# A change to a kernel

A Trainium2 kernel in raw Bass. Each change is traced through the code before it is run; then its result is given, and at the end why.

## The inputs

From the reference program:

~~~python
D_MODEL = 1024
BATCH = 1
SEQ = 256
DEPTH = 1
DEC_BATCH = 8
DEC_SEQ = 4
PAST_LEN = 1024
PAGE_SIZE = 128
SSD_HEADS = 16
SSD_HEAD_DIM = 64
SSD_INNER = SSD_HEADS * SSD_HEAD_DIM
SSD_GROUPS = 2
SSD_STATE = 128
SSD_CONV = 4
SSD_CHUNK = 128
CONV_DIM = SSD_INNER + 2 * SSD_GROUPS * SSD_STATE
ATT_HEADS = 8
ATT_HEAD_DIM = 64
ATT_WIDTH = ATT_HEADS * ATT_HEAD_DIM
DILATED_PATTERNS = ((128, 1), (512, 4), (2048, 16))
MAX_WINDOW = 2048
ATT_BLOCK = 128
MIX_WIDTH = SSD_INNER + ATT_WIDTH
IN_WIDTH = SSD_INNER + CONV_DIM + SSD_HEADS + 3 * ATT_WIDTH
N_EXPERTS = 32
TOP_K = 4
D_EXPERT = D_MODEL
SWIGLU_LIMIT = 7.0
SWIGLU_ALPHA = 1.702
MOE_BLOCK = 128
NORM_EPS = 1e-5
kernel_name = 'hymba_ssd_dilated_swa_moe_step'
_drawn_inputs = setup_inputs
def setup_inputs(seed: int = 0) -> dict:
    key = jax.random.key(seed)
    ks = jax.random.split(key, 24)
    f32 = jnp.float32
    buf = min(MAX_WINDOW, PAST_LEN)
    def nrm(k, shape, scale):
        return scale * jax.random.normal(k, shape, f32)
    dt0 = jnp.exp(jax.random.uniform(ks[7], (DEPTH, SSD_HEADS), f32, math.log(1e-3), math.log(1e-1)))
    return {
        'x_prompt': nrm(ks[0], (BATCH, SEQ, D_MODEL), 1.0),
        'x_sample': nrm(ks[1], (DEC_BATCH, DEC_SEQ, D_MODEL), 1.0),
        'state_conv': nrm(ks[2], (DEPTH, DEC_BATCH, SSD_CONV - 1, CONV_DIM), 1.0),
        'state_ssm': nrm(ks[3], (DEPTH, DEC_BATCH, SSD_HEADS, SSD_HEAD_DIM, SSD_STATE), 0.5),
        'cache_win_k': nrm(ks[4], (DEPTH, DEC_BATCH, buf, ATT_HEADS, ATT_HEAD_DIM), 1.0),
        'cache_win_v': nrm(ks[5], (DEPTH, DEC_BATCH, buf, ATT_HEADS, ATT_HEAD_DIM), 1.0),
        'norm_mix': 1.0 + nrm(ks[6], (DEPTH, D_MODEL), 0.02),
        'w_in': nrm(ks[8], (DEPTH, D_MODEL, IN_WIDTH), D_MODEL ** -0.5),
        'conv_w': nrm(ks[9], (DEPTH, SSD_CONV, CONV_DIM), SSD_CONV ** -0.5),
        'conv_b': nrm(ks[10], (DEPTH, CONV_DIM), 0.02),
        'dt_bias': dt0 + jnp.log(-jnp.expm1(-dt0)),
        'a_log': jnp.log(jax.random.uniform(ks[11], (DEPTH, SSD_HEADS), f32, 1.0, 16.0)),
        'd_skip': 1.0 + nrm(ks[12], (DEPTH, SSD_HEADS), 0.1),
        'ssd_norm': 1.0 + nrm(ks[13], (DEPTH, SSD_INNER), 0.02),
        'att_norm': 1.0 + nrm(ks[14], (DEPTH, ATT_WIDTH), 0.02),
        'w_out': nrm(ks[15], (DEPTH, MIX_WIDTH, D_MODEL), MIX_WIDTH ** -0.5),
        'norm_ffn': 1.0 + nrm(ks[16], (DEPTH, D_MODEL), 0.02),
        'router_w': nrm(ks[17], (DEPTH, D_MODEL, N_EXPERTS), D_MODEL ** -0.5),
        'router_b': nrm(ks[18], (DEPTH, N_EXPERTS), 0.01),
        'w1': nrm(ks[19], (DEPTH, N_EXPERTS, D_MODEL, 2 * D_EXPERT), D_MODEL ** -0.5),
        'b1': nrm(ks[20], (DEPTH, N_EXPERTS, 2 * D_EXPERT), 0.01),
        'w2': nrm(ks[21], (DEPTH, N_EXPERTS, D_EXPERT, D_MODEL), D_EXPERT ** -0.5),
        'b2': nrm(ks[22], (DEPTH, N_EXPERTS, D_MODEL), 0.01),
        'norm_final': 1.0 + nrm(ks[23], (D_MODEL,), 0.02),
    }
def setup_inputs(seed=0):
    import zlib
    import numpy as np
    out = dict(_drawn_inputs(seed))
    spreads = {}
    factors = {'b1': 8.0, 'b2': 8.0, 'norm_final': 2.903}
    for name, (base, spread) in spreads.items():
        noise = np.random.default_rng([zlib.crc32(name.encode()), seed]).standard_normal(out[name].shape)
        drawn = base * np.exp(spread * noise) if base else spread * noise
        out[name] = __import__('jax').numpy.asarray(drawn.astype(out[name].dtype))
    for name, factor in factors.items():
        out[name] = (out[name] * factor).astype(out[name].dtype)
    return out
~~~

## The kernel

This version passes the check below. Parts that the changes do not touch are left out, as marked.

~~~python
from contextlib import ExitStack
import numpy as np
import concourse.bass as bass
from concourse import mybir
F32 = mybir.dt.float32
BF16 = mybir.dt.bfloat16
I32 = mybir.dt.int32
U32 = mybir.dt.uint32
ALU = mybir.AluOpType
ACT = mybir.ActivationFunctionType
AX_X = mybir.AxisListType.X
P = 128
D = 1024
KT = D // P
SEQ = 256
DB, DT = 8, 4
NS = DB * DT
TOK = SEQ + NS
ROWS = [P, P, NS]
PAST = 1024
H, HP, N = 16, 64, 128
# ... lines 22 to 24 left out
CD = SSD + 2 * G * N
CT = CD // P
AH, AE = 8, 64
AW = AH * AE
MIX = SSD + AW
IN_W = SSD + CD + H + 3 * AW
NE, TOPK = 32, 4
# ... lines 32 to 36 left out
C = 64
MAX_PASS = -(-TOK // C)
SLOT = 2048
# ... lines 40 to 50 left out
XP = 3 + SEQ + DB * (3 + DT)
XS0 = 3 + SEQ
XC = XP - 3
def shape_constants():
    parts, at, pos = [], {}, 0
    def put(name, a):
        nonlocal pos
        a = np.asarray(a, np.float32)
        full = np.zeros((P, a.shape[1]), np.float32)
        full[:a.shape[0]] = a
        parts.append(full)
        at[name] = (pos, a.shape[1])
# ... lines 63 to 72 stand in the diff
    put("le_s", (s[:, None] <= s[None, :]) & same)
    put("gt_s", (s[:, None] > s[None, :]) & same)
    put("same_s", same)
    put("expert", np.tile(np.arange(NE), (P, 1)))
    put("expert_row", (r[:, None] % NE) == (np.arange(NE + 2) % NE)[None, :])
    put("thresholds", np.tile(C * np.arange(1, MAX_PASS), (P, 1)))
# ... lines 79 to 81 left out
    put("seq_cols", np.tile(((s[None, :] // DT) == np.arange(DB)[:, None]).reshape(1, -1), (P, 1)))
# ... lines 83 to 100 left out
    consts = np.concatenate(parts, 1)
# ... lines 102 to 107 left out
CONSTS, CONST_AT, BIAS_OLD, BIAS_PROMPT = shape_constants()
def mixer_steps():
    steps, nat = [], 0
    def proj(n):
        steps.append(("proj", n))
    def back(last, most=1):
# ... lines 114 to 161 left out
    steps.extend(("pv", t) for t in range(4, 8))
    steps.extend([("pv_new", 0), ("p_trans", 0), ("p_score", 1)])
    back(25)
    proj(28)
    steps.extend([("gather_o", 0), ("p_out", 0), ("p_trans", 1), ("p_score", 2)])
    back(27)
# ... lines 168 to 176 stand in the diff
    back(29)
    steps.extend([("p_out", 3), ("p_trans", 4), ("p_score", 5)])
    steps.extend(("pv", t) for t in range(12, 16))
    steps.append(("pv_new", 1))
    back(NT)
    steps.extend([("p_out", 4), ("p_trans", 5), ("p_score", 6), ("gather_o", 1)])
# ... lines 183 to 191 left out
def ring_items():
    items = [("w_in", i) for i in range(0, 8, 2)]
    for b in range(DB):
# ... lines 195 to 202 stand in the diff
TILE_ORDER = (0, 2, 1)
ITEM_AT = {item: n for n, item in enumerate(ITEMS)}
def hymba_step(nc, a, o):
    ctx = ExitStack()
    with ctx:
        sems = {}
        def sem(name):
            if name not in sems:
                sems[name] = ctx.enter_context(nc.semaphore(name))
            return sems[name]
# ... lines 213 to 215 left out
        ps = ctx.enter_context(nc.psum_tensor("ps", [P, 8, 512], F32))
# ... lines 217 to 223 left out
        def d3(ap, b):
            return ap.rearrange("p (a b) -> p a b", b=b)
        def d4(ap, b, c):
            return ap.rearrange("p (a b c) -> p a b c", b=b, c=c)
        consts = take(CONSTS.shape[1])
        def const(name, rows=P):
            start, n = CONST_AT[name]
            return consts[0:rows, start:start + n]
        ident = const("ident")
        h = d3(take(3 * D), D)
# ... lines 234 to 239 stand in the diff
        xbcP = d3(r_xbcP, XP)
        y = d3(sub(r_xbcP, 0, 3 * SSD), SSD)
        r_xbcT = take(CT * TOK)
        xbcT = d3(r_xbcT, TOK)
        mixT = d3(r_xbcT, TOK)
        r_qk = take(2 * 4 * TOK)
# ... lines 246 to 255 left out
        cw = d3(take(CT * 29), 29)
        w_dt = d3(take(KT * H), H)
        w_router = d3(take(KT * NE), NE)
        vecs = take(28)
        bvec = take(80)
        stat = take(64)
# ... lines 262 to 264 left out
        rows_small = take(128 + 80)
# ... lines 266 to 279 left out
        rows29 = r_Pb[:, 0:CD]
# ... lines 281 to 286 left out
        state = work[:, 0:DB * 8 * N].rearrange("p (b j n) -> p b j n", b=DB, j=8)
# ... lines 288 to 303 left out
        max4 = r_small[:, 16:24]
        head_max = r_small[0:4, 32:64]
        head_rows = rows_small[0:4, 0:P]
# ... lines 307 to 341 left out
        def same(c):
# ... lines 343 to 348 stand in the diff
        def slot(n):
            return ring[:, n * SLOT:(n + 1) * SLOT]
        def mix_used(eng, n):
            kind, i = ITEMS[n][0], ITEMS[n][1]
            if kind == "w_in":
# ... lines 354 to 390 left out
        def wait_nat_out(eng, i):
            if i in NAT_ON_DVE:
                eng.wait_ge(sem("nat_out_dve"), NAT_ON_DVE.index(i) + 1)
            else:
                eng.wait_ge(sem("nat_out_act"), NAT_ON_ACT.index(i) + 1)
        UT = [n for n in NAT if TILES[n][0] in "vz"]
        zeroed = sem("zeroed")
        @block.sync
# ... lines 399 to 415 stand in the diff
                s = n % MIX_RING
# ... lines 417 to 426 stand in the diff
                    for q in range(DB):
# ... lines 428 to 434 stand in the diff
                if n >= MIX_RING:
                    mix_used(sp, n - MIX_RING)
                if item[0] == "w_in":
                    c0 = TILES[item[1]][2]
                    dst, src = d3(slot(s), 2 * P), w_in[:, :, c0:c0 + 2 * P]
                elif item[0] == "w_out":
                    dst, src = d3(slot(s), D), w_out[:, 2 * item[1]:2 * item[1] + 2, :]
                elif item[0] == "k":
                    dst, src = slot(s), a["cache_win_k"][0, item[1]].rearrange("(p k) h e -> p (k h e)", k=8)[:, SLOT * item[2]:SLOT * item[2] + SLOT]
                else:
                    grp, t = item[1] // 8, item[1] % 8
                    dst, src = d3(slot(s), AW), a["cache_win_v"][0, 4 * grp:4 * grp + 4, t * P:t * P + P].rearrange("b p h e -> p b (h e)")
                sp.dma_start(dst, src).then_inc(sem(f"slot_full{s}"), 16)
# ... lines 448 to 456 left out
            def expert_loads(e, it):
                for j in range(RING):
                    s = moe_slot(j)
                    sp.wait_ge(sem("expert_slot_used"), it * RING + (j + 1))
                    if j < KT:
                        dst, src = slot(s), w1[bass.ds(e, 1), j].rearrange("e p c -> p (e c)")
                    else:
                        k2 = 2 * (j - KT)
                        dst, src = d3(slot(s), D), w2[bass.ds(e, 1), :, k2:k2 + 2].rearrange("e p k c -> p (e k) c")
# ... lines 466 to 483 left out
        def _(pool):
            nc.gpsimd.memset(xbcP[:, :, 0:3], 0.0).then_inc(zeroed, 1)
# ... lines 486 to 498 stand in the diff
            pool.wait_ge(sem("conv_out_ps"), 3)
            for i in range(8, 18):
                wait_nat_out(pool, i)
            for c in range(3):
# ... lines 503 to 510 stand in the diff
            for i in range(18, len(NAT)):
# ... lines 512 to 528 left out
            for c in range(3):
                n = ROWS[c]
                for hb in range(4):
# ... lines 532 to 538 stand in the diff
                    nc.gpsimd.memset(Xd[0], 0.0).then_inc(sem("pad_zero"), 1)
                    pool.wait_ge(sem("pad_zero"), 2)
                nc.gpsimd.tensor_tensor(d3(Xd[c % 2][0:n], HP), d3(xs[0:n, c, :], HP), ex[c % 2][0:n, 0:16].unsqueeze(2).broadcast_to([n, H, HP]),
                                        ALU.mult).then_inc(sem("Xd_ready"), 1)
            for g in range(G):
                nc.gpsimd.tensor_tensor(d3(CTm[g], NS), xbcT[:, 10 + g, SEQ:TOK].unsqueeze(1).broadcast_to([P, DB, NS]),
                                        d3(const("seq_cols"), NS), ALU.mult).then_inc(sem("CTm_ready"), 1)
            pool.wait_ge(sem("fin_out"), 16)
            nc.gpsimd.tensor_copy(d3(dAx[0:NS], HP), dA[0:NS, 32:48].unsqueeze(2).broadcast_to([NS, H, HP])).then_inc(sem("dAx_ready"), 1)
            for g in range(G):
                nc.gpsimd.tensor_tensor(Bm[0:NS, g], Bn[0:NS, 2, g * N:(g + 1) * N].unsqueeze(1).broadcast_to([NS, DB, N]),
                                        const("seq_of", NS).unsqueeze(2).broadcast_to([NS, DB, N]), ALU.mult).then_inc(sem("Bm_ready"), 1)
# ... lines 551 to 559 left out
            nc.gpsimd.memset(rt[:, 0:820], 0.0).then_inc(zeroed, 1)
# ... lines 561 to 575 left out
            pool.wait_ge(b1_parts, 5)
# ... lines 577 to 584 stand in the diff
        @block.scalar
        def _(act):
            def square_sums(i):
                n = ROWS[i]
                nc.scalar.activation(xn[0:n, i, :], h[0:n, i, :], ACT.Square, scale=D ** -0.5, accum_out=stat[0:n, i:i + 1]).then_inc(sem("ss_ready"), 1)
# ... lines 590 to 598 stand in the diff
                square_sums(c)
                act.wait_ge(sem("ss_ready"), s + 4)
                nc.scalar.activation(stat[0:n, 16 + c:17 + c], stat[0:n, c:c + 1], ACT.Sqrt, bias=stat[0:n, 60:61]).then_inc(sem("rt_ready"), 1)
            def normed_tile(c, s):
                n = ROWS[c]
                act.wait_ge(sem("rstd_ready"), s + 2)
                nc.scalar.activation(xn[0:n, c, :], h[0:n, c, :], ACT.Copy, scale=stat[0:n, 20 + c:21 + c]).then_inc(sem("xn_ready"), 1)
            def gate_exp(c, s):
# ... lines 607 to 623 stand in the diff
            nc.scalar.activation(bvec[:, 16:32], bvec[:, 16:32], ACT.Exp).then_inc(sem("ea_ready"), 1)
            for kind, i in STEPS:
                if kind == "proj" and i % 2 == 0:
                    what, j, _ = TILES[i]
                    act.wait_ge(sem("proj_ps"), i // 2 + 1)
                    src = ps[:, i % 2, 0:TOK]
                    if what == "q":
                        nc.scalar.activation(qT[:, j, :], src, ACT.Copy, scale=AE ** -0.5).then_inc(sem("proj_out_act"), 1)
                    elif what == "k":
                        nc.scalar.activation(kT[:, j, :], src, ACT.Copy).then_inc(sem("proj_out_act"), 1)
                    elif what == "x":
                        nc.scalar.activation(xbcP[:, j, 3:XS0], src[:, 0:SEQ], ACT.Copy)
                        nc.scalar.activation(d3(xbcP[:, j, XS0:XP], 7)[:, :, 3:7], d3(src[:, SEQ:TOK], DT), ACT.Copy).then_inc(sem("proj_out_act"), 1)
                    else:
                        u = UT.index(i)
                        if u >= 3:
                            act.wait_ge(sem("nat_ps"), NAT.index(UT[u - 3]) + 1)
                        nc.scalar.activation(utmp[:, u % 3, :], src, ACT.Copy).then_inc(sem("proj_out_act"), 1)
                elif kind == "silu":
                    act.wait_ge(sem("conv_ready"), i + 1)
                    src = conv_t[:, i % 2, :]
                    nc.scalar.activation(xbcT[:, i, 0:SEQ], src[:, 0:SEQ], ACT.Silu)
                    nc.scalar.activation(d3(xbcT[:, i, SEQ:TOK], DT), d3(src[:, SEQ:XC], 7)[:, :, 3:7], ACT.Silu).then_inc(sem("silu_ready"), 1)
                elif kind == "nat" and i in NAT_ON_ACT:
# ... lines 648 to 653 left out
                        act.wait_ge(sem("score_ps"), DB)
                    nc.scalar.activation(dst[:, 0:2, j * P:(j + 1) * P], d3(ps[:, 2, 0:2 * P], P), ACT.Copy)
                    nc.scalar.activation(dst[0:NS, 2, j * P:(j + 1) * P], ps[0:NS, 2, 2 * P:3 * P], ACT.Copy).then_inc(sem("nat_out_act"), 1)
# ... lines 657 to 659 left out
                elif kind == "ptrans":
# ... lines 661 to 665 left out
                    nc.scalar.activation(d3(Pb[0:NS, i, 2 * P:2 * P + 32], 8), d3(ps[0:NS, bank, 2 * P:3 * P], 32)[:, :, 0:8], ACT.Copy).then_inc(sem("PT_ready"), 1)
                elif kind == "dt":
                    act.wait_ge(sem("dt_dve"), 1)
                    nc.scalar.activation(dts[:, 144:192], dts[:, 96:144], ACT.Exp, scale=-1.0).then_inc(sem("dt_act"), 1)
                    act.wait_ge(sem("dt_dve"), 2)
                    nc.scalar.activation(dts[:, 192:240], dts[:, 96:144], ACT.Ln).then_inc(sem("dt_act"), 1)
# ... lines 672 to 678 stand in the diff
                    nc.scalar.activation(Pp[:, i % 2, 0:P], Pp[:, i % 2, 0:P], ACT.Exp, bias=stat2(i, 0), accum_out=stat2(i, 2))
                    nc.scalar.activation(Pp[:, i % 2, P:3 * P], Pp[:, i % 2, P:3 * P], ACT.Exp, bias=stat2(i, 1), accum_out=stat2(i, 3)).then_inc(sem("pp_exp"), 1)
                elif kind == "p_trans":
                    act.wait_ge(sem("ppT_ps"), i + 1)
                    nc.scalar.activation(PTp[:, i % 2, :], ps[:, 6, 0:3 * P], ACT.Copy).then_inc(sem("ppT_act"), 1)
            def chunk_sums(c):
                n = ROWS[c]
                act.wait_ge(sem("yz_ready"), c + 1)
                for g in range(G):
                    if 2 * c + g:
                        act.wait_ge(sem("y_sums"), 2 * c + g)
                    nc.scalar.activation(squares[0:n], y[0:n, c, 512 * g:512 * g + 512], ACT.Square, scale=512 ** -0.5,
                                         accum_out=stat[0:n, 2 * c + g:2 * c + g + 1]).then_inc(sem("y_sums"), 1)
# ... lines 692 to 761 left out
            with act.Fori(0, npass) as p:
                with act.Fori(0, PAIRS) as pair:
                    pt = p * PAIRS + pair
                    for u in range(2):
# ... lines 766 to 775 left out
                        for half in range(2):
                            nc.scalar.activation(ysb[C * u:C * u + C, 512 * half:512 * half + 512],
                                                 ps[C * half:C * half + C, 4, :], ACT.Copy).then_inc(sem("ysb_ready"), 1)
# ... lines 779 to 784 left out
        def _(dve):
            chain = [0]
            def link(ins):
                chain[0] += 1
                ins.then_inc(sem("dve_link"), 1)
                dve.wait_ge(sem("dve_link"), chain[0])
            def both(bank):
                return ps[:, bank:bank + 2, :].rearrange("p a b -> p (a b)")
            def row_scales(call):
                count = 5 if call else 1
# ... lines 795 to 825 stand in the diff
                    dve.wait_ge(sem("w_used"), i // 2 + 1)
# ... lines 827 to 832 stand in the diff
                        nc.vector.tensor_copy(xbcP[:, j, 3:XS0], src[:, 0:SEQ])
                        nc.vector.tensor_copy(d3(xbcP[:, j, XS0:XP], 7)[:, :, 3:7], d3(src[:, SEQ:TOK], DT)).then_inc(sem("proj_out_dve"), 1)
                    else:
                        u = UT.index(i)
                        if u >= 3:
                            dve.wait_ge(sem("nat_ps"), NAT.index(UT[u - 3]) + 1)
                        nc.vector.tensor_copy(utmp[:, u % 3, :], src).then_inc(sem("proj_out_dve"), 1)
# ... lines 840 to 853 left out
                        dve.wait_ge(sem("score_ps"), i)
# ... lines 855 to 861 left out
                elif kind == "conv":
# ... lines 863 to 867 left out
                    for k in range(1, CONV):
                        ins = nc.vector.scalar_tensor_tensor(t, xbcP[:, i, k:k + XC], cw[:, i, 24 + k:25 + k], t, ALU.mult, ALU.add)
                        if k < CONV - 1:
                            link(ins)
                    ins.then_inc(sem("conv_ready"), 1)
# ... lines 873 to 878 left out
                elif kind == "kscore":
                    dve.wait_ge(sem("score_ps"), i + 1)
# ... lines 881 to 886 left out
                    if i % 4 == 3:
# ... lines 888 to 898 stand in the diff
                    nc.vector.reciprocal(rsum[:, i:i + 1], ps[:, 3 + i, P + 8:P + 9]).then_inc(sem("rsum_ready"), 1)
                elif kind == "pv_new":
                    dve.wait_ge(sem("pv_ps"), i + 1)
                    nc.vector.scalar_tensor_tensor(d3(OVm, AE), d3(ps[:, 3, :], AE), rsum[:, i:i + 1], const("head_of").unsqueeze(2).broadcast_to([P, AH, AE]),
# ... lines 903 to 910 left out
                elif kind == "dt":
                    raw, dt, dA = dts[:, 240:288], dts[:, 0:48], dts[:, 48:96]
                    u1, e1, ln1 = dts[:, 96:144], dts[:, 144:192], dts[:, 192:240]
                    dve.wait_ge(zeroed, 2)
# ... lines 915 to 933 left out
                elif kind == "p_score":
# ... lines 935 to 942 left out
                    nc.vector.tensor_tensor_reduce(Pp[:, i % 2, 0:P], ps[:, bank, 0:P], bias_p[:, i, P:2 * P], 1.0, NEG,
                                                   ALU.add, ALU.max, stat[:, 24:25]).then_inc(sem("pmax"), 1)
                    nc.vector.tensor_tensor_reduce(Pp[:, i % 2, P:3 * P], ps[:, bank, P:3 * P], bias_p[:, i, :], 1.0, NEG,
                                                   ALU.add, ALU.max, stat[:, 25:26]).then_inc(sem("pmax"), 1)
                    dve.wait_ge(sem("pmax"), 2 * i + 2)
                    link(nc.vector.tensor_scalar(stat2(i, 0), stat[:, 24:25], -1.0, None, ALU.mult))
                    nc.vector.tensor_scalar(stat2(i, 1), stat[:, 25:26], -1.0, None, ALU.mult).then_inc(sem("ps_biased"), 1)
                elif kind == "p_out" and i % 4 == 3:
# ... lines 951 to 954 left out
                    nc.vector.tensor_tensor(att[:, 0:2, 256 * g:256 * g + 256].rearrange("p c (q e) -> p c q e", q=4), ps[:, 7, :].rearrange("p (c q e) -> p c q e", c=2, q=4),
                                            sums.unsqueeze(3).broadcast_to([P, 2, 4, AE]), ALU.mult).then_inc(sem("att_prompt_out"), 1)
            dve.wait_ge(sem("att_prompt_out"), 2)
            dve.wait_ge(sem("att_s"), 2)
            for i in range(3):
# ... lines 960 to 966 stand in the diff
                if c:
# ... lines 968 to 970 left out
                link(nc.vector.tensor_tensor(d3(GM, P)[0:n, :, 0:n], d3(ps[:, 0, 0:2 * P], P)[0:n, :, 0:n],
# ... lines 972 to 975 left out
            def weights(batch):
# ... lines 977 to 981 left out
                nc.vector.tensor_tensor(d3(Mb[batch % 2], P)[0:n, :, 0:n], d3(Lb[batch % 2], P)[0:n, :, 0:n],
                                        GM[0:n, (hb // 2) * P:(hb // 2) * P + n].unsqueeze(1).broadcast_to([n, 4, n]),
# ... lines 984 to 990 stand in the diff
                    src = ps[0:n, 6 + g, :] if c == 1 else ps[NS * g:NS * g + NS, 6, :]
                    nc.vector.tensor_tensor(d3(tmp1[0:n, 512 * g:512 * g + 512], HP), d3(src, HP),
                                            ex[c % 2][0:n, 16 + 8 * g:24 + 8 * g].unsqueeze(2).broadcast_to([n, 8, HP]), ALU.mult).then_inc(sem("yo_out"), 1)
                dve.wait_ge(sem("yo_out"), 2 * c)
# ... lines 995 to 1001 stand in the diff
            for batch in range(12):
# ... lines 1003 to 1071 left out
                dve.wait_ge(sem("xnT_ps"), KT + turn)
                n, kk = (NS, 8) if c == 2 else (P, 4)
                nc.vector.tensor_tensor(xnT[:, 4 * half:4 * half + kk, cols(c)], d3(ps[:, XT_BANK[c, half], 0:kk * n], n),
                                        vecs[:, 8 + 4 * half:8 + 4 * half + kk].unsqueeze(2).broadcast_to([P, kk, n]), ALU.mult).then_inc(sem("xnT_dve"), 1)
# ... lines 1076 to 1078 left out
                nc.vector.reciprocal(stat[0:n, 20 + c:21 + c], stat[0:n, 16 + c:17 + c]).then_inc(sem("rstd_ready"), 1)
            def choose(c, s):
                n = ROWS[c]
                dve.wait_ge(sem("rstd_ready"), s + 2)
# ... lines 1083 to 1211 left out
            row_scales(2)
            dve.wait_ge(sem("b1_in"), 80)
            for i in range(3):
                n = ROWS[i]
# ... lines 1216 to 1240 stand in the diff
                    wait_nat_out(pe, turn[1])
                elif turn[0] == "conv_out":
# ... lines 1243 to 1245 left out
            for kind, i in STEPS:
                if kind == "proj":
                    item = ("w_in", i - i % 2)
                    if i % 2 == 0:
                        mix_full(pe, item)
# ... lines 1251 to 1259 stand in the diff
                    if what == "x":
                        pe.wait_ge(sem("silu_ready"), j + 1)
                        src = xbcT[:, j, :]
                    else:
                        wait_proj_out(pe, n)
                        src = kT[:, j, :] if what == "k" else utmp[:, UT.index(n) % 3, :]
# ... lines 1266 to 1270 left out
                elif kind == "qrep":
                    pe.wait_ge(zeroed, 4)
# ... lines 1273 to 1283 left out
                elif kind == "kscore":
# ... lines 1285 to 1292 left out
                            last = nc.tensor.matmul(ps[32 * j:32 * j + 32, 4 + i % 2, 0:288], Qz[:, 4 * j + m, i, :], kTb[:, 4 * j + m, :], start=(m == 0), stop=(m == 3))
# ... lines 1294 to 1303 stand in the diff
                        pe.wait_ge(sem("PT_ready"), i - 1)
                    bank = 6 + i % 2
                    for half in range(2):
                        nc.tensor.transpose(ps[:, bank, P * half:P * half + P], Pb[:, i, P * half:P * half + P], ident)
                    nc.tensor.transpose(ps[0:NS, bank, 2 * P:3 * P], Pb[:, i, 2 * P:2 * P + NS], ident).then_inc(sem("ptrans_ps"), 1)
# ... lines 1309 to 1404 left out
            def diagonal(batch):
# ... lines 1406 to 1412 stand in the diff
                    hd = 4 * (batch % 4) + u
# ... lines 1414 to 1453 left out
            pe.wait_ge(sem("states_in"), 16 * DB)
# ... lines 1455 to 1484 left out
            def mix_turn(c, q):
                turn = [t for t in MIX_TURNS if t[:2] == (c, q)][0]
                n = ROWS[c]
                for k in range(4 * q, 12 if c == 2 else 4 * q + 4):
                    src = y[0:n, c, k * P:(k + 1) * P] if k < 8 else att[0:n, c, (k - 8) * P:(k - 7) * P]
# ... lines 1490 to 1512 left out
            def h_turn(c, half):
# ... lines 1514 to 1516 left out
                last.then_inc(sem("xnT_ps"), 1)
# ... lines 1518 to 1523 left out
            def prefix(c, s):
                n = ROWS[c]
                pe.wait_ge(sem("mask_ready"), s + 1)
                for d in TILE_ORDER[:s]:
                    m = ROWS[d]
                    nc.tensor.matmul(ps[0:n, PREFIX_BANK[c], 0:NE], const("ones", m)[:, 0:n], mask[0:m, d, :], start=(d == TILE_ORDER[0]), stop=False)
# ... lines 1530 to 1536 stand in the diff
                    if s == 2:
# ... lines 1538 to 1569 left out
            wait_mixT(pe, 1, 1)
# ... lines 1571 to 1595 stand in the diff
                n = ROWS[c]
                last = nc.tensor.matmul(ps[0:1, 1, 0:NE], const("ones", n)[:, 0:1], mask[0:n, c, :], start=(c == 0), stop=(c == 2))
# ... lines 1598 to 1712 left out
~~~

## The check

Each version is built for the chip and then run in the instruction-level simulator with its race detector on. The run must end, and the outputs must be finite and agree with the reference within bounds. A version can fail by a data race, a semaphore race, a deadlock, NaN or inf, wrong values, a read of memory that it has not written, or a refusal by the build. The simulator fills memory that was never written with NaN and refuses most reads of bytes that still belong to an earlier tile.

## Change 1, to the kernel above

~~~diff
--- before.py
+++ after.py
@@ -63,10 +63,10 @@
         pos += a.shape[1]
     r = np.arange(P)
     put("ident", np.eye(P))
+    put("ones", np.ones((P, P)))
     put("le", r[:, None] <= r[None, :])
     put("gt", r[:, None] > r[None, :])
     put("lt", r[:, None] < r[None, :])
-    put("ones", np.ones((P, P)))
     put("slot", np.tile(r % C + 1, (P, 1)))
     s = np.arange(NS)
     same = (s[:, None] // DT) == (s[None, :] // DT)
@@ -168,9 +168,9 @@
     proj(29)
     back(27)
     steps.extend([("p_out", 1), ("p_trans", 2), ("p_score", 3)])
+    steps.extend(("pv", t) for t in range(8, 12))
     back(27)
     proj(30)
-    steps.extend(("pv", t) for t in range(8, 12))
     steps.extend([("p_out", 2), ("p_trans", 3), ("p_score", 4)])
     back(29)
     proj(31)
@@ -195,8 +195,6 @@
         items += [("k", b, 0), ("k", b, 1), ("w_in", 8 + 2 * b)]
     for i in range(4):
         items += [("w_in", 24 + 2 * i)] + [("v", 4 * i + t) for t in range(4)]
-    items.remove(("w_in", 30))
-    items.insert(items.index(("v", 9)), ("w_in", 30))
     return items + [("w_out", i) for i in range(MIX // P // 2 - 1)]
 ITEMS = ring_items()
 LAST_W_OUT = MIX // P // 2 - 1
@@ -234,6 +232,8 @@
         r_xn = take(3 * D)
         xn = d3(r_xn, D)
         xs = xn
+        rstd_rows = [xn[0:ROWS[c], c, 0:P] for c in range(3)]
+        rstd_cols = xn[:, 1, 512:512 + TOK]
         r_xnT = take(KT * TOK)
         xnT = d3(r_xnT, TOK)
         r_xbcP = take(CT * XP)
@@ -343,6 +343,7 @@
             return const("ones") if c < 2 else const("same_s", NS)
         def cols(c):
             return slice(P * c, P * c + ROWS[c])
+        FIRST_BANK = (2, 3, 4, 6)
         def stat2(hd, which):
             return st4[:, 8 * which + hd:8 * which + hd + 1]
         block = ctx.enter_context(nc.Block())
@@ -399,17 +400,7 @@
         def _(sp):
             sp.dma_start(h[:, 0:2, :], a["x_prompt"][0].rearrange("(i p) d -> p i d", p=P)).then_inc(sem("x_in"), 16)
             sp.dma_start(h[0:NS, 2, :], a["x_sample"].rearrange("b t d -> (b t) d")).then_inc(sem("x_in"), 16)
-            sp.dma_start(consts, a["consts"]).then_inc(sem("const_in"), 16)
-            sp.dma_start(rows_small[0:8, 0:P], a["norm_mix"][0].rearrange("(k p) -> k p", p=P)).then_inc(sem("vec_in"), 16)
-            sp.dma_start(rows_small[8:16, 0:P], a["norm_ffn"][0].rearrange("(k p) -> k p", p=P)).then_inc(sem("vec_in"), 16)
-            sp.dma_start(rows_small[16:24, 0:P], a["ssd_norm"][0].rearrange("(k p) -> k p", p=P)).then_inc(sem("vec_in"), 16)
-            sp.dma_start(rows_small[24:28, 0:P], a["att_norm"][0].rearrange("(k p) -> k p", p=P)).then_inc(sem("vec_in"), 16)
-            for i, name in enumerate(("dt_bias", "a_log", "d_skip")):
-                sp.dma_start(rows_small[0:1, P + 16 * i:P + 16 * i + 16], a[name]).then_inc(sem("vec_in"), 16)
-            sp.dma_start(rows_small[0:1, P + 48:P + 80], a["router_b"]).then_inc(sem("vec_in"), 16)
-            sp.dma_start(rows29[0:24, :], a["state_conv"][0].rearrange("b t c -> (b t) c")).then_inc(sem("rows_in"), 16)
-            sp.dma_start(rows29[24:28, :], a["conv_w"][0]).then_inc(sem("rows_in"), 16)
-            sp.dma_start(rows29[28:29, :], a["conv_b"]).then_inc(sem("rows_in"), 16)
+            sp.dma_start(consts[:, 2 * P:], a["consts"][:, 2 * P:]).then_inc(sem("const_in"), 16)
             w_in = a["w_in"][0].rearrange("(k p) c -> p k c", p=P)
             w_out = a["w_out"][0].rearrange("(k p) c -> p k c", p=P)
             for n, item in enumerate(ITEMS):
@@ -417,10 +408,6 @@
                 if n == MIX_RING:
                     sp.dma_start(w_dt, a["w_in"][0].rearrange("(k p) c -> p k c", p=P)[:, :, DT0:DT0 + H]).then_inc(sem("small_w_in"), 16)
                     sp.dma_start(w_router, a["router_w"][0].rearrange("(k p) c -> p k c", p=P)).then_inc(sem("small_w_in"), 16)
-                if item == ("w_in", 26):
-                    sp.wait_ge(sem("score_ps"), DB)
-                    for b in range(4):
-                        sp.dma_start(state[:, b], a["state_ssm"][0, b].rearrange("(j h) p n -> (h p) j n", j=8)).then_inc(sem("states_in"), 16)
                 if item == ("v", 12):
                     sp.wait_ge(sem("conv_o"), 3)
                     sp.dma_start(o["conv_prompt"], conv_o[0:3]).then_inc(sem("conv_out"), 16)
@@ -428,7 +415,7 @@
                         sp.dma_start(o["conv_sample"][q], conv_o[7 * q + 7:7 * q + 10, :]).then_inc(sem("conv_out"), 16)
                 if item == ("w_out", 0):
                     sp.wait_ge(sem("conv_out"), 16 * (DB + 1))
-                    for b in range(4, DB):
+                    for b in range(DB):
                         if b == 6:
                             sp.wait_ge(sem("go_ps"), 2)
                         sp.dma_start(state[:, b], a["state_ssm"][0, b].rearrange("(j h) p n -> (h p) j n", j=8)).then_inc(sem("states_in"), 16)
@@ -486,13 +473,13 @@
             nc.gpsimd.memset(dts, 0.0).then_inc(zeroed, 1)
             nc.gpsimd.memset(stat[:, 60:61], EPS)
             nc.gpsimd.memset(stat[:, 0:24], 1.0).then_inc(zeroed, 1)
-            pool.wait_ge(sem("const_in"), 16)
+            pool.wait_ge(sem("ident_in"), 16)
             nc.gpsimd.tensor_copy(four_times.rearrange("p m (q c) -> p m q c", q=4), d3(ident, 32).unsqueeze(2).broadcast_to([P, 4, 4, 32])).then_inc(zeroed, 1)
             for name, src, i0 in (("k", k_nat, 0), ("v", v, 4)):
                 for i in range(i0, i0 + 4):
                     wait_nat_out(pool, i)
-                pool.dma_start(o[name + "_prompt"].rearrange("(i p) h e -> p i (h e)", p=P), src[:, 0:2, :]).then_inc(sem(name + "_out"), 16)
-                pool.dma_start(o[name + "_sample"].rearrange("t h e -> t (h e)"), src[0:NS, 2, :]).then_inc(sem(name + "_out"), 16)
+                pool.dma_start(o[name + "_prompt"].rearrange("(i p) h e -> p i (h e)", p=P), src[:, 0:2, :]).then_inc(sem("kv_out"), 16)
+                pool.dma_start(o[name + "_sample"].rearrange("t h e -> t (h e)"), src[0:NS, 2, :]).then_inc(sem("kv_out"), 16)
             dA = dts[:, 48:96]
             dt = dts[:, 0:48]
             pool.wait_ge(sem("dt_ready"), 1)
@@ -503,8 +490,8 @@
                 n = ROWS[c]
                 x3 = d3(xs[0:n, c, :], HP)
                 nc.gpsimd.tensor_tensor(d3(y[0:n, c, :], HP), x3, bvec[0:n, 32:48].unsqueeze(2).broadcast_to([n, H, HP]),
-                                        ALU.mult).then_inc(sem("DX_ready"), 1)
-                pool.wait_ge(sem("DX_ready"), c + 1)
+                                        ALU.mult).then_inc(sem("X_ready"), 1)
+                pool.wait_ge(sem("X_ready"), 2 * c + 1)
                 nc.gpsimd.tensor_tensor(x3, x3, dt[0:n, 16 * c:16 * c + 16].unsqueeze(2).broadcast_to([n, H, HP]),
                                         ALU.mult).then_inc(sem("X_ready"), 1)
             pool.wait_ge(sem("att_prompt_out"), 2)
@@ -532,7 +519,7 @@
                     decays_in(4 * c + hb)
                     if hb == 1 and c:
                         gated(c - 1)
-                pool.wait_ge(sem("X_ready"), c + 1)
+                pool.wait_ge(sem("X_ready"), 2 * c + 2)
                 pool.wait_ge(sem("ex_ready"), c + 1)
                 if c == 2:
                     pool.wait_ge(sem("st_ps"), 1)
@@ -577,8 +564,7 @@
             nc.gpsimd.tensor_copy(b1p[64:96], b1s[64:96]).then_inc(b1_parts, 1)
             pool.wait_ge(b1_parts, 6)
             nc.gpsimd.memset(GT, 0.0).then_inc(sem("moe_free"), 1)
-            pool.wait_ge(sem("k_out"), 32)
-            pool.wait_ge(sem("v_out"), 32)
+            pool.wait_ge(sem("kv_out"), 64)
             pool.wait_ge(sem("conv_out"), 16 * (DB + 1))
             pool.wait_ge(sem("fin_out"), 16)
             pool.wait_ge(sem("ssm_s_out"), 16 * 8)
@@ -590,9 +576,6 @@
             def norm_rows(call):
                 act.wait_ge(sem("ss_ready"), 3 * call + 3)
                 nc.scalar.activation(stat[:, 16:19], stat[:, 0:3], ACT.Sqrt, bias=stat[:, 60:61]).then_inc(sem("rt_ready"), 1)
-                if call == 0:
-                    act.wait_ge(sem("rstd_ready"), 1)
-                    nc.scalar.activation(xn[:, 0, :], h[:, 0, :], ACT.Copy, scale=stat[:, 20:21]).then_inc(sem("xn_ready"), 1)
             def norm_tile(c, s):
                 n = ROWS[c]
                 act.wait_ge(sem("h_mixed"), (2, 5, 3)[c])
@@ -607,17 +590,26 @@
                 n = ROWS[c]
                 act.wait_ge(sem("mask_ready"), s + 1)
                 nc.scalar.activation(e4[0:n, c], e4[0:n, c], ACT.Exp, accum_out=rs1[0:n, c:c + 1]).then_inc(sem("exp_ready"), 1)
-            def xT_evac(call, g0):
-                for k in range(1, KT, 2):
-                    act.wait_ge(sem("xnT_ps"), call * KT + k + 1)
-                    nc.scalar.activation(xnT[:, k, :], ps[:, k % 4, 0:TOK], ACT.Copy, scale=vecs[:, g0 + k:g0 + k + 1]).then_inc(sem("xnT_act"), 1)
+            act.dma_start(consts[:, 0:2 * P], a["consts"][:, 0:2 * P]).then_inc(sem("ident_in"), 16)
+            act.dma_start(rows_small[0:8, 0:P], a["norm_mix"][0].rearrange("(k p) -> k p", p=P)).then_inc(sem("vec_in"), 16)
+            act.dma_start(rows_small[8:16, 0:P], a["norm_ffn"][0].rearrange("(k p) -> k p", p=P)).then_inc(sem("vec_in"), 16)
+            act.dma_start(rows_small[16:24, 0:P], a["ssd_norm"][0].rearrange("(k p) -> k p", p=P)).then_inc(sem("vec_in"), 16)
+            act.dma_start(rows_small[24:28, 0:P], a["att_norm"][0].rearrange("(k p) -> k p", p=P)).then_inc(sem("vec_in"), 16)
+            for i, name in enumerate(("dt_bias", "a_log", "d_skip")):
+                act.dma_start(rows_small[0:1, P + 16 * i:P + 16 * i + 16], a[name]).then_inc(sem("vec_in"), 16)
+            act.dma_start(rows_small[0:1, P + 48:P + 80], a["router_b"]).then_inc(sem("vec_in"), 16)
+            act.dma_start(rows29[0:24, :], a["state_conv"][0].rearrange("b t c -> (b t) c")).then_inc(sem("rows_in"), 16)
+            act.dma_start(rows29[24:28, :], a["conv_w"][0]).then_inc(sem("rows_in"), 16)
+            act.dma_start(rows29[28:29, :], a["conv_b"]).then_inc(sem("rows_in"), 16)
             act.wait_ge(zeroed, 3)
+            nc.scalar.activation(stat[:, 61:62], stat[:, 60:61], ACT.Sqrt)
             act.wait_ge(sem("x_in"), 32)
             square_sums(0)
             square_sums(2)
             norm_rows(0)
-            act.wait_ge(sem("vecs_ready"), 1)
-            xT_evac(0, 0)
+            for k in range(4):
+                act.wait_ge(sem("xnT_ps"), k + 1)
+                nc.scalar.activation(xnT[:, k, :], ps[:, FIRST_BANK[k], 0:TOK], ACT.Copy).then_inc(sem("xnT_act"), 1)
             act.dma_start(bias_o, a["bias_old"]).then_inc(sem("att_bias_in"), 16)
             act.dma_start(bias_p, a["bias_prompt"].rearrange("p (h k) -> p h k", h=AH)).then_inc(sem("att_bias_in"), 16)
             act.wait_ge(sem("vecs_ready"), 2)
@@ -672,7 +664,7 @@
                 elif kind == "conv_out":
                     act.wait_ge(sem("conv_out_ps"), i + 1)
                     if i == 0:
-                        act.wait_ge(sem("k_out"), 32)
+                        act.wait_ge(sem("kv_out"), 32)
                     nc.scalar.activation(conv_o[:, 512 * i:512 * i + 512], ps[0:59, 2, :], ACT.Copy).then_inc(sem("conv_o"), 1)
                 elif kind == "p_score":
                     act.wait_ge(sem("ps_biased"), i + 1)
@@ -795,31 +787,35 @@
                 dve.wait_ge(sem("rt_ready"), count)
                 nc.vector.reciprocal(stat[:, 20:23], stat[:, 16:19]).then_inc(sem("rstd_ready"), 1)
                 dve.wait_ge(sem("rstd_ready"), count)
-            def scale_rows():
-                for i in (1, 2):
-                    n = ROWS[i]
-                    nc.vector.tensor_scalar(xn[0:n, i, :], h[0:n, i, :], stat[0:n, 20 + i:21 + i], None, ALU.mult).then_inc(sem("xn_ready"), 1)
-            def xT_evac(call, g0):
-                for k in range(0, KT, 2):
-                    dve.wait_ge(sem("xnT_ps"), call * KT + k + 1)
-                    nc.vector.tensor_scalar(xnT[:, k, :], ps[:, k % 4, 0:TOK], vecs[:, g0 + k:g0 + k + 1], None, ALU.mult).then_inc(sem("xnT_dve"), 1)
             dve.wait_ge(zeroed, 3)
             dve.wait_ge(sem("x_in"), 32)
             nc.vector.tensor_tensor_reduce(xn[:, 1, :], h[:, 1, :], h[:, 1, :], 1.0 / D, 0.0, ALU.mult, ALU.add, stat[:, 1:2]).then_inc(sem("ss_ready"), 1)
+            row_scales(0)
+            for c in range(3):
+                ins = nc.vector.tensor_copy(rstd_rows[c], stat[0:ROWS[c], 20 + c:21 + c].broadcast_to([ROWS[c], P]))
+            ins.then_inc(sem("rstd_rows_ready"), 1)
+            dve.wait_ge(sem("rstd_ps"), 1)
+            nc.vector.tensor_copy(rstd_cols, ps[:, 5, 0:TOK])
             dve.wait_ge(sem("vecs_to_lanes"), 1)
-            nc.vector.tensor_copy(vecs, ps[:, 7, 0:28]).then_inc(sem("vecs_ready"), 1)
+            nc.vector.tensor_copy(vecs[:, 0:28], ps[:, 7, 0:28]).then_inc(sem("vecs_ready"), 1)
             nc.vector.tensor_copy(bvec, ps[:, 7, 32:112]).then_inc(sem("vecs_ready"), 1)
-            row_scales(0)
-            scale_rows()
-            xT_evac(0, 0)
-            dve.wait_ge(sem("vecs_to_lanes"), 2)
-            link(nc.vector.tensor_copy(cw, d3(ps[:, 6, 0:CT * 29], 29)))
-            for i in range(CT):
-                ins = nc.vector.tensor_copy(d3(xbcP[:, i, XS0:XP], 7)[:, :, 0:3], d3(cw[:, i, 0:24], 3))
-            link(ins)
-            dve.wait_ge(sem("ea_ready"), 1)
-            link(nc.vector.tensor_scalar(bvec[:, 16:32], bvec[:, 16:32], -1.0, None, ALU.mult))
-            dve.wait_ge(zeroed, 1)
+            dve.wait_ge(sem("vecs_ready"), 2)
+            for k in range(4):
+                dve.wait_ge(sem("xnT_act"), k + 1)
+                nc.vector.scalar_tensor_tensor(xnT[:, k, :], xnT[:, k, :], vecs[:, k:k + 1], rstd_cols, ALU.mult, ALU.mult).then_inc(sem("xnT_dve"), 1)
+            for k in range(4, KT):
+                dve.wait_ge(sem("xnT_ps"), k + 1)
+                nc.vector.scalar_tensor_tensor(xnT[:, k, :], ps[:, FIRST_BANK[k % 4], 0:TOK], vecs[:, k:k + 1], rstd_cols, ALU.mult, ALU.mult).then_inc(sem("xnT_dve"), 1)
+            dve.wait_ge(sem("const_in"), 16)
+            def conv_weights():
+                dve.wait_ge(sem("vecs_to_lanes"), 2)
+                link(nc.vector.tensor_copy(cw, d3(ps[:, 6, 0:CT * 29], 29)))
+                dve.wait_ge(zeroed, 1)
+                for i in range(CT):
+                    ins = nc.vector.tensor_copy(d3(xbcP[:, i, XS0:XP], 7)[:, :, 0:3], d3(cw[:, i, 0:24], 3))
+                link(ins)
+                dve.wait_ge(sem("ea_ready"), 1)
+                link(nc.vector.tensor_scalar(bvec[:, 16:32], bvec[:, 16:32], -1.0, None, ALU.mult))
             for kind, i in STEPS:
                 if kind == "proj" and i % 2 == 1:
                     what, j, _ = TILES[i]
@@ -827,6 +823,8 @@
                     src = ps[:, i % 2, 0:TOK]
                     if what == "q":
                         nc.vector.tensor_scalar(qT[:, j, :], src, AE ** -0.5, None, ALU.mult).then_inc(sem("proj_out_dve"), 1)
+                        if i == 1:
+                            conv_weights()
                     elif what == "k":
                         nc.vector.tensor_copy(kT[:, j, :], src).then_inc(sem("proj_out_dve"), 1)
                     elif what == "x":
@@ -888,11 +886,11 @@
                         dve.wait_ge(sem("score_biased"), i + 1)
                         nc.vector.tensor_tensor(max4[:, i - 3:i + 1], row_max[:, 0, i - 3:i + 1], row_max[:, 1, i - 3:i + 1], ALU.max).then_inc(sem("max_ready"), 1)
                 elif kind == "max_out":
-                    dve.wait_ge(sem("max_ps"), i + 1)
+                    dve.wait_ge(sem("head_ps"), 2 * i + 1)
                     link(nc.vector.tensor_reduce(d3(head_max, 8), ps[0:4, 3 + i, 0:P].rearrange("p (j q c) -> p j c q", j=4, q=4), AX_X, ALU.max))
                     nc.vector.tensor_copy(head_rows.rearrange("p (j q c) -> p j q c", j=4, q=4), d3(head_max, 8).unsqueeze(2).broadcast_to([4, 4, 4, 8])).then_inc(sem("head_max_ready"), 1)
                 elif kind == "max_back":
-                    dve.wait_ge(sem("back_ps"), i + 1)
+                    dve.wait_ge(sem("head_ps"), 2 * i + 2)
                     nc.vector.tensor_scalar(neg_max[:, 4 * i:4 * i + 4], ps[:, 3 + i, P:P + 4], -1.0, None, ALU.mult).then_inc(sem("negmax_ready"), 1)
                 elif kind == "sums":
                     dve.wait_ge(sem("sums_ps"), i + 1)
@@ -960,7 +958,7 @@
                 n = ROWS[i]
                 link(nc.vector.tensor_tensor_reduce(tmp1[0:n, 0:AW], att[0:n, i, :], att[0:n, i, :], 1.0 / AW, EPS,
                                                     ALU.mult, ALU.add, stat[0:n, 6 + i:7 + i]))
-            dve.wait_ge(sem("v_out"), 32)
+            dve.wait_ge(sem("kv_out"), 64)
             def chunk_start(c):
                 n = ROWS[c]
                 dve.wait_ge(sem("gram_ps"), c + 1)
@@ -984,7 +982,7 @@
                                         ALU.mult).then_inc(sem("M_ready"), 1)
             def add_carried(c):
                 n = ROWS[c]
-                dve.wait_ge(sem("DX_ready"), c + 1)
+                dve.wait_ge(sem("X_ready"), 2 * c + 1)
                 dve.wait_ge(sem("yo_ps"), c)
                 dve.wait_ge(sem("ex_ready"), c + 1)
                 for g in range(G):
@@ -995,7 +993,7 @@
                 link(nc.vector.tensor_tensor(y[0:n, c, :], y[0:n, c, :], tmp1[0:n], ALU.add))
             def add_diagonal(c):
                 n = ROWS[c]
-                dve.wait_ge(sem("DX_ready"), c + 1)
+                dve.wait_ge(sem("X_ready"), 2 * c + 1)
                 dve.wait_ge(sem("yd_ps"), 4 * c + 4)
                 nc.vector.tensor_tensor(y[0:n, c, :], y[0:n, c, :], both(4)[0:n], ALU.add).then_inc(sem("yd_out"), 1)
             chunk_start(0)
@@ -1216,25 +1214,24 @@
                 nc.vector.scalar_tensor_tensor(h[0:n, i, :], h[0:n, i, :], stat[0:n, 20 + i:21 + i], nfin[0:n], ALU.mult, ALU.mult).then_inc(sem("y_final"), 1)
         @block.tensor
         def _(pe):
-            pe.wait_ge(sem("const_in"), 16)
+            def first_tokens(k):
+                for c in range(3):
+                    last = nc.tensor.transpose(ps[:, FIRST_BANK[k % 4], cols(c)], h[0:ROWS[c], c, k * P:(k + 1) * P], ident[0:ROWS[c], 0:ROWS[c]])
+                last.then_inc(sem("xnT_ps"), 1)
+            pe.wait_ge(sem("ident_in"), 16)
+            pe.wait_ge(sem("x_in"), 32)
+            for k in range(4):
+                first_tokens(k)
+            pe.wait_ge(sem("rstd_rows_ready"), 1)
+            for c in range(3):
+                last = nc.tensor.transpose(ps[:, 5, cols(c)], rstd_rows[c], ident[0:ROWS[c], 0:ROWS[c]])
+            last.then_inc(sem("rstd_ps"), 1)
             pe.wait_ge(sem("vec_in"), 16 * 8)
             nc.tensor.transpose(ps[:, 7, 0:28], rows_small[0:28, 0:P], ident[0:28, 0:28])
             nc.tensor.matmul(ps[:, 7, 32:112], const("ones")[0:1, :], rows_small[0:1, P:P + 80], start=True, stop=True).then_inc(sem("vecs_to_lanes"), 1)
-            def transposed_tokens():
-                pe.wait_ge(sem("xn_ready"), 3)
-                for k in range(KT):
-                    if k >= 4:
-                        pe.wait_ge(sem("xnT_dve" if k % 2 == 0 else "xnT_act"), k // 2 - 1)
-                    for c in range(3):
-                        last = nc.tensor.transpose(ps[:, k % 4, cols(c)], xn[0:ROWS[c], c, k * P:(k + 1) * P], ident[0:ROWS[c], 0:ROWS[c]])
-                    last.then_inc(sem("xnT_ps"), 1)
-                pe.wait_ge(sem("xnT_dve"), 4)
-                pe.wait_ge(sem("xnT_act"), 4)
-            pe.wait_ge(sem("rows_in"), 48)
-            for i in range(CT):
-                last = nc.tensor.transpose(ps[:, 6, 29 * i:29 * i + 29], rows29[0:29, P * i:P * i + P], ident[0:29, 0:29])
-            last.then_inc(sem("vecs_to_lanes"), 1)
-            transposed_tokens()
+            for k in range(4, KT):
+                pe.wait_ge(sem("xnT_act"), k - 3)
+                first_tokens(k)
             turn = [None, 0]
             def turn_waits():
                 if turn[0] == "nat":
@@ -1251,9 +1248,18 @@
                     if i >= 2:
                         wait_proj_out(pe, i - 2)
                     w = d3(slot(ITEM_AT[item] % MIX_RING), 2 * P)
+                    if i == 2:
+                        pe.wait_ge(sem("const_in"), 16)
                     for k in range(KT):
+                        if i == 0:
+                            pe.wait_ge(sem("xnT_dve"), k + 1)
                         last = nc.tensor.matmul(ps[:, i % 2, 0:TOK], w[:, k, (i % 2) * P:(i % 2) * P + P], xnT[:, k, :], start=(k == 0), stop=(k == KT - 1))
                     last.then_inc(sem("w_used" if i % 2 else "proj_ps"), 1)
+                    if i == 1:
+                        pe.wait_ge(sem("rows_in"), 48)
+                        for m in range(CT):
+                            last = nc.tensor.transpose(ps[:, 6, 29 * m:29 * m + 29], rows29[0:29, P * m:P * m + P], ident[0:29, 0:29])
+                        last.then_inc(sem("vecs_to_lanes"), 1)
                 elif kind == "nat":
                     n = NAT[i]
                     what, j, _ = TILES[n]
@@ -1294,10 +1300,10 @@
                     last.then_inc(sem("score_ps"), 1)
                 elif kind == "max_out":
                     pe.wait_ge(sem("max_ready"), i + 1)
-                    nc.tensor.transpose(ps[0:4, 3 + i, 0:P], max4[:, 4 * i:4 * i + 4], ident).then_inc(sem("max_ps"), 1)
+                    nc.tensor.transpose(ps[0:4, 3 + i, 0:P], max4[:, 4 * i:4 * i + 4], ident).then_inc(sem("head_ps"), 1)
                 elif kind == "max_back":
                     pe.wait_ge(sem("head_max_ready"), i + 1)
-                    nc.tensor.transpose(ps[:, 3 + i, P:P + 4], head_rows, ident[0:4, 0:4]).then_inc(sem("back_ps"), 1)
+                    nc.tensor.transpose(ps[:, 3 + i, P:P + 4], head_rows, ident[0:4, 0:4]).then_inc(sem("head_ps"), 1)
                 elif kind == "ptrans":
                     pe.wait_ge(sem("score_exp"), i + 1)
                     if i >= 2:
@@ -1406,7 +1412,7 @@
                 c = batch // 4
                 n = ROWS[c]
                 pe.wait_ge(sem("M_ready"), batch + 1)
-                pe.wait_ge(sem("X_ready"), c + 1)
+                pe.wait_ge(sem("X_ready"), 2 * c + 2)
                 if batch % 4 == 0 and c:
                     pe.wait_ge(sem("yd_out"), c)
                 for u in range(4):
@@ -1530,7 +1536,7 @@
                 nc.tensor.matmul(ps[0:n, PREFIX_BANK[c], 0:NE], const("lt", n)[:, 0:n], mask[0:n, c, :], start=(s == 0), stop=True).then_inc(sem("prefix_ps"), 1)
             def gather_tile(c, s):
                 n = ROWS[c]
-                pe.wait_ge(sem("xn_ready"), s + 4)
+                pe.wait_ge(sem("xn_ready"), s + 1)
                 pe.wait_ge(sem("S_ready"), s + 1)
                 for half in range(2):
                     last = nc.tensor.matmul(ps[:, 6 + half, :], S1[0:n, c, :], xn[0:n, c, 512 * half:512 * half + 512], start=(s == 0), stop=(s == 2))
@@ -1571,25 +1577,25 @@
             wait_mixT(pe, 1, 2)
             def first_router():
                 pe.wait_ge(sem("small_w_in"), 32)
-                pe.wait_ge(sem("xnT_dve"), 6)
+                pe.wait_ge(sem("xnT_dve"), 10)
                 router(0, range(KT))
                 pe.wait_ge(sem("h_mixed"), 3)
                 h_turn(2, 0)
             def sample_router():
-                pe.wait_ge(sem("xnT_dve"), 7)
+                pe.wait_ge(sem("xnT_dve"), 11)
                 router(2, range(KT))
             mixed(1, 0, natural, {3: first_router, 8: sample_router, 10: lambda: prefix(0, 0)})
             def half_routed():
                 pe.wait_ge(sem("h_mixed"), 4)
                 h_turn(1, 0)
             def half_scored():
-                pe.wait_ge(sem("xnT_dve"), 8)
+                pe.wait_ge(sem("xnT_dve"), 12)
                 router(1, range(4))
             mixed(1, 1, leaving, {2: lambda: prefix(2, 1), 4: lambda: gather_tile(0, 0), 7: lambda: gather_tile(2, 1), 9: half_routed, 11: half_scored})
             last = None
             pe.wait_ge(sem("h_mixed"), 5)
             h_turn(1, 1)
-            pe.wait_ge(sem("xnT_dve"), 9)
+            pe.wait_ge(sem("xnT_dve"), 13)
             router(1, range(4, KT))
             prefix(1, 2)
             for c in range(3):
~~~

### Trace

1. The hunks, in order:
   - Constants: "ones" moves to columns 128..255 of `consts`.
   - Steps: `pv` 8..11 go before `back(27)` and `proj(30)`.
   - Ring: `("w_in", 30)` returns to its place before v12.
   - New views: `rstd_rows` (xn columns 0:128) and `rstd_cols` (xn[:,1,512:800]).
   - `FIRST_BANK` = banks 2, 3, 4, 6.
   - Sync: loses the small row loads and the early state loads; consts now load from column 256.
   - Pool: waits `ident_in`; `k_out`/`v_out` become `kv_out`; `DX_ready` merges into `X_ready`.
   - Scalar: gains the small loads, a Sqrt into stat[:,61:62] and plain copies into xnT; its scaling of xn goes; `conv_out` waits `kv_out` 32.
   - Vector: builds rstd columns and scales xnT; `conv_weights` follows tile 1; `max_ps`/`back_ps` become `head_ps`.
   - Tensor: transposes raw h; the conv rows are transposed after proj 1; counts of `xnT_dve` and `xn_ready` shift.

2. Constants. Does anything read an unloaded column? `ident` (0:128) and "ones" (128:256) come under `ident_in`, which tensor and Pool wait for. The rest is under `const_in`, which vector awaits before STEPS and tensor at i == 2. Pool's later `const("seq_cols")` sits behind `dt_ready`, a vector increment made after `const_in`. Closed.

3. The first transposes and their banks. For k=0..3 tensor writes banks 2, 3, 4, 6; scalar copies each after `xnT_ps` k+1. For k=4 tensor waits `xnT_act` 1, so bank 2 has been read; for k=7 it waits 4, so bank 6 has been read. Vector reads k=4..7 after `xnT_ps` 5..8. Bank 5 holds rstd and bank 7 the vectors. Conv rows go to bank 6 after proj 1, which follows proj 0's wait `xnT_dve` 8, so vector has left bank 6. No overlap.

4. Rstd. Scalar's `square_sums` writes xn rows 0 and 2 as scratch, and vector writes row 1. `row_scales(0)` waits `rt_ready` 1, set by a Sqrt that waited `ss_ready` 3, so the scratch writes precede `rstd_rows`. Tensor waits `rstd_rows_ready`, whose increment sits on the last of three copies in vector's strict FIFO. Transposing [n,128] gives [128,n] in bank 5, which vector copies after `rstd_ps`.
   Is `rstd_cols` read stale? The Trainium skill's Vector engine page warns that a same-engine read-after-write needs a semaphore. Two later vector copies intervene and `vecs_ready` 2 is awaited, so the earlier copy is done. Closed.

5. The arithmetic. xnT[:,k] = h.T × norm_mix × rstd per token. For k<4 it is scaled in place after `xnT_act` k+1; for k≥4 straight from PSUM, with only one tensor input from PSUM. Proj 0 waits `xnT_dve` k+1 for each k. The values agree with the former path.

6. Shifted counts. `xnT_dve` gave 4 and now gives 8, so 6, 7, 8, 9 become 10, 11, 12, 13. `xn_ready` lost its three first increments, so s+4 becomes s+1. `xnT_act` stays at 4. `vec_in` is 4+3+1 = 8 loads and `rows_in` 3. All agree.

7. `conv_weights`. Could vector and tensor wait on each other? Tensor at i == 1 increments `w_used`, then transposes the rows and raises `vecs_to_lanes` to 2, with no vector wait between. Vector evacuates tile 1, then waits 2. `ea_ready` comes from scalar after `vecs_ready` 2, set earlier. No cycle.

8. Ring. The list now runs w_in 28, v8..11, w_in 30, v12..15; the steps run proj 28, 29, pv 8..11, proj 30, 31, pv 12..15. Load order equals use order. All eight state loads now precede `w_out` 0, and tensor waits `states_in` 128 in total.

9. `X_ready`. Pool raises 2c+1 (D product), waits for it, then 2c+2. Both come from one engine in order, the next product being behind the scaling in Pool's queue. Vector's 2c+1 and tensor's 2c+2 match. `head_ps` is raised only by tensor: 1, 2 for group 0 and 3, 4 for group 1, if max_out and max_back alternate; those steps are in left-out lines.

10. `kv_out`. Pool code:
    `for i in range(i0, i0 + 4): wait_nat_out(pool, i)`, then two `dma_start(...).then_inc(sem("kv_out"), 16)`.
    The loop runs first for k, with natural tiles 0..3, then for v, with 4..7. No wait on `kv_out` lies between the pairs. Four DMAs therefore add 16 each, 64 in all. The vector and final Pool waits ask for 64, which is sound.

11. The remaining wait is scalar's `act.wait_ge(sem("kv_out"), 32)` before it writes `conv_o`. It replaces `k_out` 32, so its purpose is that both k stores are complete. Does 32 mean that? Only if no v store can add before both k stores are complete. The v stores need natural tiles 4..7 evacuated. Would some of those follow the wait in scalar's order? `conv_out` emits the conv tail of xbcP for all x tiles. The ring loads q and k as tiles 0..7, then 8..23, then z from 24; Pool's indices put v at naturals 4..7, before x and B at 8..17. So v naturals are likely back well before the last x tile is projected, and conv tails need that tile. The exact steps are left out, but no printed line holds v's stores behind `conv_o`.

12. Does the queue order help? Both pairs are issued by Pool. The DMA page states that DMAs through one engine or queue are not ordered in completion, that each of up to 16 engines adds its own +1, and that two DMAs in flight sharing a semaphore let a wait pass early through the later DMA's increments. So a mix of parts of k and v stores can bring `kv_out` to 32 while a k store still reads its source. The old separate semaphores ruled that out: `k_out` 32 was the total of its own two DMAs. Every other DMA wait on the diff's changed lines is on a semaphore's full total; among them this one alone is partial.

13. If the wait passes early, scalar overwrites through `conv_o` whatever the k stores still read, as the wait's existence implies the memory is shared. That data race would be a consequence; the wait that different increments can meet comes first.

14. Weighing. The initial norm path, ring and counts close. The one fault is `kv_out` 32 of 64 with the v stores unordered against it. Forecast: the race detector reports a semaphore race on that wait; a pass would need the v stores to be ordered behind it by hidden steps, or a detector that treats one queue's DMAs as in order.

Verdict before the run: it fails with a semaphore race (chance of passing: 13 in 100).

### Result

The version failed with a semaphore race.

~~~text
SemaphoreRace: Activation (I-773) waits for semaphore $133 kv_out >= 32, which can be met by Pool (I-475) (incremented it to 16), Pool (I-476) (incremented it to 32) and also by Pool (I-481) (incremented it to 48), Pool (I-482) (incremented it to 64): on hardware the wait may pass after either.
~~~

## Trying a fix

Steps 11 and 12 found it. I-773 is scalar's `kv_out` wait for 32; I-475 and I-476 are the k stores, I-481 and I-482 the v stores. The v increments are ordered after neither that wait nor the k increments. A Pool wait for 32 before the v stores orders them.

~~~diff
--- before.py
+++ after.py
@@ -479,4 +479,6 @@
                 for i in range(i0, i0 + 4):
                     wait_nat_out(pool, i)
+                if name == "v":
+                    pool.wait_ge(sem("kv_out"), 32)
                 pool.dma_start(o[name + "_prompt"].rearrange("(i p) h e -> p i (h e)", p=P), src[:, 0:2, :]).then_inc(sem("kv_out"), 16)
                 pool.dma_start(o[name + "_sample"].rearrange("t h e -> t (h e)"), src[0:NS, 2, :]).then_inc(sem("kv_out"), 16)
~~~

Only the two k stores can bring `kv_out` to 32, because Pool issues the v stores after both have completed; the total stays 64. The new wait depends only on stores already issued, so it adds no cycle, and scalar's wait keeps its count. The waits for 64 ask for the full total. The remaining risk is a second fault hidden behind the first, in the shifted counts or in left-out lines. Chance of passing: 87 in 100.

The patched version passed the check.

The pass confirms that Pool's wait before the v stores removes the reported race; it does not test the other hunks one by one, and the patched version was not run on a chip. The patch cures the fault and keeps the merged semaphore and the count of 32. It gives up the overlap of k and v stores: Pool, with all its later work, now waits until both k stores are complete.

## Why change 1 failed

The rule that decides the case comes from the Trainium skill's DMA page: two DMAs in flight that share a semaphore can let a partial wait pass early. Among DMAs' increments, one that the wait did not count is safe only when it is ordered after the wait or after the increments that the wait counted. Before the change `k_out` had two DMAs, and 32 was its total.

On a chip the wait can pass early (not run). Harm follows if `conv_o` overlaps `k_nat`, which the old `k_out` wait makes likely; the allocation is left out.

The trace in hindsight. Steps 10 to 12 reached the cause, and the deciding ones hold.

Step 9 says "Both come from one engine in order, the next product being behind the scaling in Pool's queue." That holds for the counts. The Trainium skill's GPSIMD page says consecutive Pool instructions are not a barrier between the cores, but each core starts the next instruction only after its share of the one before, and an instruction completes only when all eight cores are done, so the increments of `X_ready` arrive in order. The next product reads and writes other rows of `xs` and `y` along their middle index, so it needs no wait on the scaling. The patched version keeps those lines and passed.

Step 11 guessed at steps in left-out lines when it called v's naturals "likely back" early; the message lists both pairs as able to meet the wait. Step 13 inferred shared memory from the wait alone, and the runs do not test that.

To carry over. When two groups of DMAs are merged onto one semaphore, check every wait for less than the new total: it does not show that the first group is complete unless every increment of the later group that the wait does not count is ordered after that wait or after the increments that the wait counts, as by a wait for them before the uncounted DMAs are issued.
